# A change to a kernel

A Trainium2 kernel in Tile. Each change is traced through the code before it is run; then its result is given, and at the end why.

## The inputs

From the reference program:

~~~python
D_MODEL = 1024
BATCH = 1
SEQ = 1024
DEPTH = 2
GRID_W = 64
CTX_LEN = 256
N_MIXERS = 2
MIXER_ATTN = 0
MIXER_POOL = 1
N_HEADS = 8
HEAD_DIM = 64
V_DIM = 2 * HEAD_DIM
QK_WIDTH = N_HEADS * 2 * HEAD_DIM
V_WIDTH = N_HEADS * V_DIM
ROPE_BASE = 10000.0
ROPE_PAIRS_PER_AXIS = HEAD_DIM // 4
POOL_WINDOWS = (2, 4, 8, 16)
N_POOL_GROUPS = len(POOL_WINDOWS)
POOL_GROUP = D_MODEL // N_POOL_GROUPS
D_FF = -(-8 * D_MODEL // (3 * 256)) * 256
Q_BLOCK = 128
ALPHA = (2.0 * DEPTH) ** 0.25
BETA = (8.0 * DEPTH) ** -0.25
LN_EPS = 1e-5
N_MOD = 6
N_ATTN_LAYERS = (DEPTH + 1) // 2
N_POOL_LAYERS = DEPTH // 2
kernel_name = "hybrid_diffattn_pool_dit_backbone"
_drawn_inputs = setup_inputs
def setup_inputs(seed: int = 0) -> dict:
    key = jax.random.key(seed)
    ks = jax.random.split(key, 16)
    D = D_MODEL
    f32 = jnp.float32
    return {
        "x": jax.random.normal(ks[0], (BATCH, SEQ, D), f32),
        "c": jax.random.normal(ks[1], (BATCH, D), f32),
        "ctx": jax.random.normal(ks[2], (BATCH, CTX_LEN, D), f32),
        "c_ctx": jax.random.normal(ks[3], (D,), f32),
        "w_mod": jax.random.normal(ks[4], (DEPTH, D, N_MOD * D), f32) * (0.5 * D ** -0.5),
        "b_mod": jax.random.normal(ks[5], (DEPTH, N_MOD * D), f32) * 0.01,
        "ln_g": 1.0 + 0.02 * jax.random.normal(ks[6], (DEPTH, 2, D), f32),
        "ln_b": 0.02 * jax.random.normal(ks[7], (DEPTH, 2, D), f32),
        "attn_w_qkv": jax.random.normal(ks[8], (N_ATTN_LAYERS, D, QK_WIDTH + QK_WIDTH + V_WIDTH), f32) * D ** -0.5,
        "attn_lambda": 0.1 * jax.random.normal(ks[9], (N_ATTN_LAYERS, 4, HEAD_DIM), f32),
        "attn_subln_g": 1.0 + 0.02 * jax.random.normal(ks[10], (N_ATTN_LAYERS, V_DIM), f32),
        "attn_w_o": jax.random.normal(ks[11], (N_ATTN_LAYERS, V_WIDTH, D), f32) * (V_WIDTH ** -0.5 * BETA),
        "pool_w": jax.random.normal(ks[12], (N_POOL_LAYERS, N_POOL_GROUPS, POOL_GROUP, POOL_GROUP), f32) * (POOL_GROUP ** -0.5 * BETA),
        "pool_scale": 0.5 + 0.05 * jax.random.normal(ks[13], (N_POOL_LAYERS, D), f32),
        "ffn_w_in": jax.random.normal(ks[14], (DEPTH, D, 2 * D_FF), f32) * D ** -0.5,
        "ffn_w_out": jax.random.normal(ks[15], (DEPTH, D_FF, D), f32) * (D_FF ** -0.5 * BETA),
    }
def setup_inputs(seed=0):
    import zlib
    import numpy as np
    out = dict(_drawn_inputs(seed))
    spreads = {}
    factors = {'ctx': 5.329, 'b_mod': 8.0, 'attn_lambda': 8.0, 'attn_subln_g': 33.722, 'pool_scale': 8.0}
    for name, (base, spread) in spreads.items():
        noise = np.random.default_rng([zlib.crc32(name.encode()), seed]).standard_normal(out[name].shape)
        drawn = base * np.exp(spread * noise) if base else spread * noise
        out[name] = __import__('jax').numpy.asarray(drawn.astype(out[name].dtype))
    for name, factor in factors.items():
        out[name] = (out[name] * factor).astype(out[name].dtype)
    return out
~~~

## The kernel

This version passes the check below. Parts that the changes do not touch are left out, as marked.

~~~python
import math
from contextlib import ExitStack
import numpy as np
import concourse.bass as bass
import concourse.tile as tile
from concourse import mybir
from concourse.masks import make_identity
from concourse._compat import with_exitstack
F32 = mybir.dt.float32
F32R = mybir.dt.float32r
AF = mybir.ActivationFunctionType
ALU = mybir.AluOpType
AX = mybir.AxisListType
PSUM = bass.MemoryType.PSUM
DRAM = bass.MemoryType.DRAM
P = 128
D = 1024
KT = D // P
T = 1024
CTX = 256
TA = T + CTX
NH = 8
HD = 64
NTT = TA // P
FF = 2816
NFF = FF // P
DEPTH = 2
ALPHA = (2.0 * DEPTH) ** 0.25
EPS = 1e-5
LAM_INIT = 0.8 - 0.6 * math.exp(0.0)
QSCALE = HD ** -0.5
WINDOWS = (2, 4, 8, 16)
GRID_W = 64
ROPE_BASE = 10000.0
@with_exitstack
def backbone(ctx: ExitStack, tc: tile.TileContext, a: dict, out: bass.AP):
    nc = tc.nc
    V, S, G, PE, SP = nc.vector, nc.scalar, nc.gpsimd, nc.tensor, nc.sync
    const = ctx.enter_context(tc.tile_pool(name="const", bufs=1))
    def ctile(shape, name, dt=F32):
        return const.tile(shape, dt, name=name, tag=name)
    def sub_hi(out_ap, full, hi):
        V.tensor_tensor(out_ap, full, hi.bitcast(F32), ALU.subtract)
    c_sb = ctile([P, KT, 2], "c_sb")
    SP.dma_start(c_sb, a["cond"])
    ident = ctile([P, P], "ident")
# ... lines 47 to 54 stand in the diff
    S.activation(sc_sb, c_sb, AF.Silu)
    bmod = ctile([P, 2, 48], "bmod")
    lng = ctile([P, 4, KT], "lng")
    lnb = ctile([P, 4, KT], "lnb")
    subg = ctile([P, 1], "subg")
# ... lines 60 to 69 stand in the diff
        SP.dma_start(pscale, a["pscale"])
        SP.dma_start(lamv, a["lam"].partition_broadcast(P))
        prod = ctile([P, 2, HD], "lamprod")
        V.tensor_tensor(prod[:, 0, :], lamv[:, 0, :], lamv[:, 1, :], ALU.mult)
        V.tensor_tensor(prod[:, 1, :], lamv[:, 2, :], lamv[:, 3, :], ALU.mult)
        ls = ctile([P, 2], "lamsum")
        V.reduce_sum(ls, prod, axis=AX.X)
        le = ctile([P, 2], "lamexp")
        S.activation(le, ls, AF.Exp)
        V.scalar_tensor_tensor(neglam, le[:, 1:2], -LAM_INIT, le[:, 0:1], ALU.add, ALU.subtract)
    dram = ctx.enter_context(tc.tile_pool(name="dram", bufs=1, space=DRAM))
# ... lines 81 to 87 stand in the diff
            SP.dma_start(wt, a["w_mod"][l, k2 * 2 * P:(k2 + 1) * 2 * P, b * 512:(b + 1) * 512]
                         .rearrange("(k p) f -> p k f", p=P))
# ... lines 90 to 152 stand in the diff
                    wh, wl = parts[k]
                    PE.matmul(ps, lhsT=hT_hi[:, k, ts_], rhs=wh, start=(k == 0), stop=False)
                    PE.matmul(ps, lhsT=hT_hi[:, k, ts_], rhs=wl, start=False, stop=False)
# ... lines 156 to 269 stand in the diff
            SP.dma_start(kk.bitcast(F32), k_d[g][2 * hl:2 * hl + 2].rearrange("m s f d t -> (s f d) m t"))
            qds = []
            for c in range(2):
                qd = pb.tile([P, 2, 2, 512], F32R, name="qd", tag="qd", bufs=3)
                for m in range(2):
                    for r in range(2):
                        SP.dma_start(qd[r * 64:(r + 1) * 64, m].bitcast(F32),
                                     q_d[g][2 * hl + m, :, :, :, c * 512:(c + 1) * 512]
                                     .rearrange("s f d t -> (f d) s t"))
                qds.append(qd)
# ... lines 280 to 297 stand in the diff
    psL = ctx.enter_context(tc.tile_pool(name="psL", bufs=4, space=PSUM, reuse_waits="tile"))
    def bank():
        return psM.tile([P, 512], F32, name="mm", tag="mm")
    def lbank():
        return psL.tile([P, 512], F32, name="ln", tag="ln")
    zT = pz.tile([P, KT, T], F32, name="zT", tag="zT")
    hh = [None, None]
    def ln_rows(t, dst):
        t0 = t * P
        st = pf.tile([P, 2, 6], F32, name="st", tag="st", bufs=4)
        pp = []
        for hf in range(2):
            p_ = lbank()
            for j in range(4):
                PE.transpose(p_[:, j * P:(j + 1) * P], zT[:, hf * 4 + j, t0:t0 + P], ident)
            V.bn_stats(st[:, hf, :], p_)
            pp.append(p_)
        mv = pf.tile([P, 2], F32, name="mv", tag="mv", bufs=4)
        V.bn_aggr(mv, st.rearrange("p a b -> p (a b)"))
        V.tensor_scalar(mv[:, 1:2], mv[:, 1:2], EPS / (ALPHA * ALPHA), None, ALU.add)
        G.tensor_tensor(mv[:, 1:2], mv[:, 1:2], mhalf[:, 0:1], ALU.pow)
        nb = pf.tile([P, 1], F32, name="nb", tag="nb", bufs=4)
        V.tensor_scalar(nb, mv[:, 0:1], mv[:, 1:2], -1.0, ALU.mult, ALU.mult)
        for hf in range(2):
            S.activation(dst[:, hf * 512:(hf + 1) * 512], pp[hf], AF.Identity, bias=nb, scale=mv[:, 1:2])
    def ln_to_ffn(c, li, mA, mB):
        rows = []
        for t in range(4):
            xn = pf.tile([P, D], F32, name="xn", tag="a_hi", bufs=5)
            ln_rows(4 * c + t, xn)
            rows.append(xn)
        hh[c] = halves(c, "h")
        cs = slice(c * 512, (c + 1) * 512)
        for k in range(KT):
            p_ = lbank()
            for t in range(4):
                PE.transpose(p_[:, t * P:(t + 1) * P], rows[t][:, k * P:(k + 1) * P], ident)
            hf_ = pf.tile([P, 512], F32, name="hf", tag="sg_", bufs=2)
            V.tensor_scalar(hf_, p_, mA[:, k:k + 1], mB[:, k:k + 1], ALU.mult, ALU.add)
            S.copy(hh[c][0][:, k, :], hf_)
            sub_hi(hh[c][1][:, k, :], hf_, hh[c][0][:, k, :])
            S.activation(zT[:, k, cs], p_, AF.Identity, bias=lnb[:, li, k:k + 1], scale=lng[:, li, k:k + 1])
    def ln_mod_vectors(li, l, sh, sc):
        shv, scv = modv[l][:, sh * 8:sh * 8 + 8], modv[l][:, sc * 8:sc * 8 + 8]
        A = ctile([P, KT], f"A{li}")
        B = ctile([P, KT], f"B{li}")
        t1 = ctile([P, KT], f"t{li}")
        V.tensor_scalar(t1, scv, 1.0, None, ALU.add)
        V.tensor_tensor(A, t1, lng[:, li, :], ALU.mult)
        V.tensor_tensor(B, t1, lnb[:, li, :], ALU.mult)
        V.tensor_tensor(B, B, shv, ALU.add)
        return A, B
    def gate_vector(l, gi, name):
        gt = ctile([P, KT], name)
        V.tensor_scalar(gt, modv[l][:, gi * 8:gi * 8 + 8], 1.0 / ALPHA, None, ALU.mult)
        return gt
    def split_in(src):
        wr = pf.tile([P, KT, P], F32, name="wir", tag="wir", bufs=2)
        SP.dma_start(wr, src)
        wh = pf.tile([P, KT, P], F32R, name="wih", tag="wih", bufs=4)
        wl = pf.tile([P, KT, P], F32R, name="wil", tag="wil", bufs=4)
        S.copy(wh, wr)
        sub_hi(wl, wr, wh)
        return wh, wl
    def mm3(p_, wh, wl, xh, xl, first, last):
        PE.matmul(p_, lhsT=wh, rhs=xh, start=first, stop=False)
        PE.matmul(p_, lhsT=wh, rhs=xl, start=False, stop=False)
        PE.matmul(p_, lhsT=wl, rhs=xh, start=False, stop=last)
    def accumulate(d, c, p_, gate):
        cs = slice(c * 512, (c + 1) * 512)
        V.scalar_tensor_tensor(zT[:, d, cs], p_, gate[:, d:d + 1], zT[:, d, cs], ALU.mult, ALU.add)
    for k in range(KT):
        SP.dma_start(zT[:, k, :], a["xT"][k * P:(k + 1) * P, :])
    g1 = gate_vector(0, 2, "g1_0")
    A0, B0 = ln_mod_vectors(0, 0, 3, 4)
    g2 = gate_vector(0, 5, "g2_0")
    for c in range(2):
        for d in range(KT):
            wh, wl = split_in(a["w_o"][d])
            p_ = bank()
            for h in range(NH):
                mm3(p_, wh[:, h, :], wl[:, h, :], on[c][0][:, h, :], on[c][1][:, h, :], h == 0, h == NH - 1)
            accumulate(d, c, p_, g1)
        ln_to_ffn(c, 0, A0, B0)
    def ffn(l, gate, beside=None, after=None):
        groups = [2, 4, 4, 4, 4, 4]
        j0 = 0
        for gi, n in enumerate(groups):
            at = [(pf.tile([P, T], F32R, name="a_hi", tag="a_hi", bufs=5),
                   pf.tile([P, T], F32R, name="a_lo", tag="a_lo", bufs=5)) for _ in range(n)]
            def inp(i, c, w):
                cs = slice(c * 512, (c + 1) * 512)
                gu = []
                for s in range(2):
                    wh, wl = w[s]
                    p_ = bank()
                    for k in range(KT):
                        mm3(p_, wh[:, k, :], wl[:, k, :], hh[c][0][:, k, :], hh[c][1][:, k, :],
                            k == 0, k == KT - 1)
                    gu.append(p_)
                sg_ = pf.tile([P, 512], F32, name="sg_", tag="sg_", bufs=2)
                S.activation(sg_, gu[0], AF.Silu)
                V.tensor_tensor(sg_, gu[1], sg_, ALU.mult)
                S.copy(at[i][0][:, cs], sg_)
                sub_hi(at[i][1][:, cs], sg_, at[i][0][:, cs])
            def weights(i):
                return [split_in(a["w_in"][l, j0 + i, :, s]) for s in range(2)]
            if gi == 0:
                ws = [weights(i) for i in range(n)]
# ... lines 407 to 409 left out
            else:
                for i in range(n):
                    w = weights(i)
                    if beside is not None:
# ... lines 414 to 416 left out
            def outp(d, cset):
                wr = pf.tile([P, 4, P], F32, name="wpr", tag="wpr", bufs=2)
                SP.dma_start(wr[:, 0:n], a["w_out"][l, d, :, j0:j0 + n, :])
                wh = pf.tile([P, 4, P], F32R, name="wph", tag="wph", bufs=3)
                wl = pf.tile([P, 4, P], F32R, name="wpl", tag="wpl", bufs=3)
                S.copy(wh[:, 0:n], wr[:, 0:n])
                sub_hi(wl[:, 0:n], wr[:, 0:n], wh[:, 0:n])
                for c in cset:
                    cs = slice(c * 512, (c + 1) * 512)
                    p_ = bank()
                    for i in range(n):
                        mm3(p_, wh[:, i, :], wl[:, i, :], at[i][0][:, cs], at[i][1][:, cs], i == 0, i == n - 1)
# ... lines 429 to 439 left out
    def ln_to_pool(c):
        xr[c] = phh.tile([P, 4, D], F32, name=f"xr{c}", tag=("h_hi1", "h_lo1")[c])
        for t in range(4):
            ln_rows(4 * c + t, xr[c][:, t, :])
    ffn(0, g2, beside=lambda j: gemv_half(pf, psL, "ln", 1, j - 3, ("sg_", "wir"), (2, 2)) if 3 <= j < 15 else None,
        after=ln_to_pool)
    A1, B1 = ln_mod_vectors(1, 1, 0, 1)
    g1p = gate_vector(1, 2, "g1_1")
    V.tensor_tensor(g1p, g1p, pscale, ALU.mult)
    A2, B2 = ln_mod_vectors(2, 1, 3, 4)
    g2b = gate_vector(1, 5, "g2_1")
    NT = T // P
    zero_r = ctile([P, 512], "zero_r", F32R)
    V.memset(zero_r.bitcast(F32), 0.0)
    for c in range(2):
        cs = slice(c * 512, (c + 1) * 512)
        for g in range(4):
            wr = pf.tile([P, 2, 256], F32, name="pwr", tag="wpr", bufs=2)
            SP.dma_start(wr, a["pool_w"][g].rearrange("(i p) o -> p i o", p=P))
            wh = pf.tile([P, 2, 256], F32R, name="pwh", tag="wph", bufs=3)
            wl = pf.tile([P, 2, 256], F32R, name="pwl", tag="wpl", bufs=3)
            S.copy(wh, wr)
            sub_hi(wl, wr, wh)
            band = pf.tile([P, 3, P + 16], F32, name="band", tag="wpr", bufs=2)
            SP.dma_start(band, a["band"][g])
            ph = pf.tile([P, 2, 512], F32R, name="ph", tag="a_lo", bufs=5)
            pl_ = pf.tile([P, 2, 512], F32R, name="pl_", tag="a_lo", bufs=5)
            for i in range(2):
                k = 2 * g + i
                ks = slice(k * P, (k + 1) * P)
                px = lbank()
                for t in range(4):
                    PE.transpose(px[:, t * P:(t + 1) * P], xr[c][:, t, ks], ident)
                S.activation(zT[:, k, cs], px, AF.Identity, bias=lnb[:, 1, k:k + 1], scale=lng[:, 1, k:k + 1])
                pd = lbank()
                PE.matmul(pd, lhsT=zero_r[:, 0:P], rhs=zero_r, start=True, stop=False)
                tiles = [t for t in range(4 * c - 1, 4 * c + 5) if 0 <= t < NT]
                for n_, t in enumerate(tiles):
                    lo_ = max(t * P - 8, c * 512)
                    hi_ = min(t * P + P + 8, (c + 1) * 512)
                    kind = 0 if t == 0 else (2 if t == NT - 1 else 1)
                    PE.matmul(pd[:, lo_ - c * 512:hi_ - c * 512], lhsT=xr[t // 4][:, t % 4, ks],
                              rhs=band[:, kind, lo_ - t * P + 8:hi_ - t * P + 8],
                              start=False, stop=(n_ == len(tiles) - 1))
                S.activation(ph[:, i, :], pd, AF.Copy, scale=A1[:, k:k + 1])
                V.scalar_tensor_tensor(pl_[:, i, :], pd, A1[:, k:k + 1], ph[:, i, :].bitcast(F32),
                                       ALU.mult, ALU.subtract)
            for o in range(2):
                p_ = bank()
                for i in range(2):
                    os_ = slice(o * P, (o + 1) * P)
                    mm3(p_, wh[:, i, os_], wl[:, i, os_], ph[:, i, :], pl_[:, i, :], i == 0, i == 1)
                accumulate(2 * g + o, c, p_, g1p)
        ln_to_ffn(c, 2, A2, B2)
    gb = []
    def last_norm(c):
        if c == 0:
            gb.append(phh.tile([P, 2, D], F32, name="gb", tag="h_lo0"))
            SP.dma_start(gb[0], a["lnlast"].partition_broadcast(P))
        xo = phh.tile([P, 4, D], F32, name="xo", tag=f"h_hi{c}")
        for t in range(4):
            xn = xo[:, t, :]
            ln_rows(4 * c + t, xn)
            V.tensor_tensor(xn, xn, gb[0][:, 0, :], ALU.mult)
            V.tensor_tensor(xn, xn, gb[0][:, 1, :], ALU.add)
            SP.dma_start(out[(4 * c + t) * P:(4 * c + t + 1) * P, :], xn)
    ffn(1, g2b, after=last_norm)
def _rope_tables():
    pairs = HD // 4
    rows = T // GRID_W
    row = np.repeat(np.arange(rows, dtype=np.float32), GRID_W)
    col = np.tile(np.arange(GRID_W, dtype=np.float32), rows)
    inv = np.power(np.float32(ROPE_BASE), -np.arange(pairs, dtype=np.float32) / np.float32(pairs)).astype(np.float32)
    ang = np.concatenate([row[:, None] * inv, col[:, None] * inv], axis=-1)
    return [np.ascontiguousarray(np.tile(f(ang).T, (4, 1)), np.float32) for f in (np.cos, np.sin)]
def _bands():
    r = np.zeros((4, P, 3, P + 16), np.float32)
    for kind, tile_ in enumerate((0, 3, T // P - 1)):
        for g, w in enumerate(WINDOWS):
            for j in range(P + 16):
                t = tile_ * P + j - 8
                if not 0 <= t < T:
                    continue
                lo, hi = max(t - w // 2, 0), min(t + w - w // 2, T)
                for s in range(max(lo, tile_ * P), min(hi, (tile_ + 1) * P)):
                    r[g, s - tile_ * P, kind, j] = np.float32(1.0) / np.float32(hi - lo)
                if tile_ * P <= t < (tile_ + 1) * P:
                    r[g, t - tile_ * P, kind, j] -= np.float32(1.0)
    return r
def kernel(**inputs):
    import concourse.bacc as _bacc
    from concourse.bass_utils import run_bass_kernel_spmd as _run
    f = {k: np.asarray(v) for k, v in inputs.items()}
    cosT, sinT = _rope_tables()
    lay = np.ascontiguousarray
    def featv(v):
        return lay(v.reshape(v.shape[:-1] + (v.shape[-1] // P, P)))
    w_qkv = f["attn_w_qkv"][0].reshape(KT, P, 3, D)
    w_qk = w_qkv[:, :, 0:2].reshape(KT, P, 2, 4, 4, 2, 32).transpose(2, 3, 5, 1, 0, 4, 6).reshape(2, 4, 2, P, KT, P)
    arrays = {
        "xT": lay(f["x"][0].T),
# ... lines 541 to 546 stand in the diff
        "lnlast": lay(np.stack([f["ln_g"][1, 1], f["ln_b"][1, 1]])),
        "subg": lay(f["attn_subln_g"][0].reshape(P, 1)),
        "pscale": lay(f["pool_scale"][0].reshape(KT, P).T),
        "lam": lay(f["attn_lambda"][0]),
        "cosT": cosT,
        "sinT": sinT,
        "band": _bands(),
        "w_qk": lay(w_qk),
        "w_v": lay(w_qkv[:, :, 2].reshape(KT, P, 2, 512).transpose(2, 1, 0, 3)),
        "w_o": lay(f["attn_w_o"][0].reshape(NH, P, KT, P).transpose(2, 1, 0, 3)),
        "pool_w": lay(f["pool_w"][0]),
        "w_in": lay(f["ffn_w_in"].reshape(2, KT, P, 2, NFF, P).transpose(0, 4, 2, 3, 1, 5)),
        "w_out": lay(f["ffn_w_out"].reshape(2, NFF, P, KT, P).transpose(0, 3, 2, 1, 4)),
    }
    nc = _bacc.Bacc("TRN2", target_bir_lowering=False, num_devices=1)
    aps = {n: nc.dram_tensor(f"in_{n}", v.shape, mybir.dt.from_np(v.dtype), kind="ExternalInput").ap()
           for n, v in arrays.items()}
    o = nc.dram_tensor("out_0", (T, D), F32, kind="ExternalOutput").ap()
    with tile.TileContext(nc) as tc:
        backbone(tc, aps, o)
    r = _run(nc, [{f"in_{n}": v for n, v in arrays.items()}], core_ids=[0])
    return r.results[0]["out_0"].reshape(1, T, D)
~~~

## The check

Each version is built for the chip and then run in the instruction-level simulator with its race detector on. The run must end, and the outputs must be finite and agree with the reference within bounds. A version can fail by a data race, a semaphore race, a deadlock, NaN or inf, wrong values, a read of memory that it has not written, or a refusal by the build. The simulator fills memory that was never written with NaN and refuses most reads of bytes that still belong to an earlier tile. Tile gives a tile its slot at its first write; tiles of one tag take their slots in the order in which the code first writes them, while other ready work may be reordered; a deadlock over slots is found when the kernel is built.

## Change 1, to the kernel above

~~~diff
--- before.py
+++ after.py
@@ -47,8 +47,6 @@
     make_identity(nc, ident)
     ones_f = ctile([P, P], "ones_f")
     V.memset(ones_f, 1.0)
-    ones_r = ctile([P, P], "ones_r", F32R)
-    V.tensor_copy(ones_r, ones_f)
     mhalf = ctile([P, 4], "mhalf")
     V.memset(mhalf, -0.5)
     sc_sb = ctile([P, KT, 2], "sc_sb")
@@ -60,10 +58,9 @@
     pscale = ctile([P, KT], "pscale")
     lamv = ctile([P, 4, HD], "lamv")
     neglam = ctile([P, 1], "neglam")
-    mod1 = ctile([P, 16, 2], "mod1")
+    modx = ctile([P, 16], "modx")
     modv = [ctile([P, 48], f"modv{l}") for l in range(2)]
     def small_loads():
-        SP.dma_start(bmod, a["bmod"])
         SP.dma_start(lng, a["lng"])
         SP.dma_start(lnb, a["lnb"])
         SP.dma_start(subg, a["subg"])
@@ -81,7 +78,7 @@
     q_d = [dram.tile([4, 2, 2, 32, T], F32, name=f"q_d{g}", tag=f"q_d{g}") for g in range(4)]
     k_d = [dram.tile([4, 2, 2, 32, TA], F32, name=f"k_d{g}", tag=f"k_d{g}") for g in range(4)]
     v_d = [dram.tile([4, P, NTT, P], F32, name=f"v_d{g}", tag=f"v_d{g}") for g in range(2)]
-    def gemv_half(pool, psum, pstag, l, b, tags, bufs):
+    def gemv_half(pool, psum, pstag, l, b, tags, bufs, j=0):
         acc = pool.tile([P, 512], F32, name="gacc", tag=tags[0], bufs=bufs[0])
         for k2 in range(KT // 2):
             wt = pool.tile([P, 2, 512], F32, name="gw", tag=tags[1], bufs=bufs[1])
@@ -90,63 +87,34 @@
             for i in range(2):
                 k = 2 * k2 + i
                 if k == 0:
-                    V.tensor_scalar(acc, wt[:, i, :], sc_sb[:, 0, 0:1], None, ALU.mult)
+                    V.tensor_scalar(acc, wt[:, i, :], sc_sb[:, 0, j:j + 1], None, ALU.mult)
                 else:
-                    V.scalar_tensor_tensor(acc, wt[:, i, :], sc_sb[:, k, 0:1], acc, ALU.mult, ALU.add)
-        pg = psum.tile([P, 4], F32, name="pg", tag=pstag)
+                    V.scalar_tensor_tensor(acc, wt[:, i, :], sc_sb[:, k, j:j + 1], acc, ALU.mult, ALU.add)
+        pg = psum.tile([P, 4, P], F32, name="pg", tag=pstag)
         for i in range(4):
-            PE.matmul(pg[:, i:i + 1], lhsT=acc[:, i * P:(i + 1) * P], rhs=ones_f[:, 0:1], start=True, stop=True)
-        V.tensor_tensor(modv[l][:, b * 4:(b + 1) * 4], pg, bmod[:, l, b * 4:(b + 1) * 4], ALU.add)
+            PE.matmul(pg[:, i, :], lhsT=acc[:, i * P:(i + 1) * P], rhs=ones_f, start=True, stop=True)
+        V.tensor_tensor((modx if j else modv[l])[:, b * 4:(b + 1) * 4], pg[:, :, 0], bmod[:, l, b * 4:(b + 1) * 4], ALU.add)
     with ExitStack() as actx:
         pa = actx.enter_context(tc.tile_pool(name="pa", bufs=1, reuse_waits="tile"))
         psA = actx.enter_context(tc.tile_pool(name="psA", bufs=8, reuse_waits="tile", space=PSUM))
-        rows = [psA.tile([P, 512], F32, name="mm", tag="mm") for _ in range(4)]
-        for k in range(KT):
-            for b in range(2):
-                wm = pa.tile([P, D], F32, name="wm", tag="wr", bufs=3)
-                SP.dma_start(wm, a["w_mod"][0, k * P:(k + 1) * P, b * D:(b + 1) * D])
-                for n in range(2):
-                    PE.matmul(rows[2 * b + n][0:2, :], lhsT=sc_sb[:, k, :], rhs=wm[:, n * 512:(n + 1) * 512],
-                              start=(k == 0), stop=(k == KT - 1))
-        small_loads()
-        tp = psA.tile([P, 16, 2], F32, name="tp", tag="mm")
-        for n in range(4):
-            rs = pa.tile([2, 512], F32, name="rs", tag="ta", bufs=2)
-            S.copy(rs, rows[n][0:2, :])
-            for b in range(4):
-                PE.transpose(tp[:, n * 4 + b, :], rs[:, b * P:(b + 1) * P], ident[0:2, 0:2])
-        V.tensor_tensor(mod1, tp, bmod[:, 0, 0:16].unsqueeze(2).broadcast_to([P, 16, 2]), ALU.add)
-        V.tensor_scalar(mod1[:, 8:16, :], mod1[:, 8:16, :], 1.0, None, ALU.add)
-        hT_hi = pa.tile([P, KT, TA], F32R, name="hT_hi", tag="hT_hi")
-        hT_lo = pa.tile([P, KT, TA], F32R, name="hT_lo", tag="hT_lo")
-        for k in range(KT):
-            xk = pa.tile([P, TA], F32, name="xk", tag="xk", bufs=2)
-            SP.dma_start(xk[:, 0:CTX], a["ctxT"][k * P:(k + 1) * P, :])
-            SP.dma_start(xk[:, CTX:TA], a["xT"][k * P:(k + 1) * P, :])
-            for (lo_t, hi_t, j) in ((0, CTX, 1), (CTX, TA, 0)):
-                sl = slice(lo_t, hi_t)
-                V.tensor_scalar(xk[:, sl], xk[:, sl], mod1[:, 8 + k, j:j + 1], mod1[:, k, j:j + 1],
-                                ALU.mult, ALU.add)
-            S.copy(hT_hi[:, k, :], xk)
-            sub_hi(hT_lo[:, k, :], xk, hT_hi[:, k, :])
-        cosT = pa.tile([P, T], F32, name="cosT", tag="cosT")
-        sinT = pa.tile([P, T], F32, name="sinT", tag="sinT")
-        SP.dma_start(cosT, a["cosT"])
-        SP.dma_start(sinT, a["sinT"])
         def split_w(shape, src):
-            wr = pa.tile(shape, F32, name="wr", tag="wr", bufs=3)
+            wr = pa.tile(shape, F32, name="wr", tag="wr", bufs=2)
             SP.dma_start(wr, src)
-            wh = pa.tile(shape, F32R, name="wh", tag="wh", bufs=5)
-            wl = pa.tile(shape, F32R, name="wl", tag="wl", bufs=5)
+            wh = pa.tile(shape, F32R, name="wh", tag="wh", bufs=6)
+            wl = pa.tile(shape, F32R, name="wl", tag="wl", bufs=6)
             S.copy(wh, wr)
             sub_hi(wl, wr, wh)
             return wh, wl
-        def project_v(g):
+        def weights_v(g):
             parts = []
             for k2 in range(KT // 2):
                 wh, wl = split_w([P, 2, 512], a["w_v"][g, :, 2 * k2:2 * k2 + 2, :])
                 parts += [(wh[:, 0, :], wl[:, 0, :]), (wh[:, 1, :], wl[:, 1, :])]
-            for tt in range(NTT):
+            return parts
+        def project_v(g, parts):
+            for tt in list(range(2, NTT)) + [0, 1]:
+                if tt in (4, 7):
+                    between()
                 ts_ = slice(tt * P, (tt + 1) * P)
                 ps = psA.tile([P, 512], F32, name="mm", tag="mm")
                 for k in range(KT):
@@ -156,114 +124,205 @@
                     PE.matmul(ps, lhsT=hT_lo[:, k, ts_], rhs=wh, start=False, stop=(k == KT - 1))
                 vt = pa.tile([P, 4, P], F32, name="vt", tag="vt", bufs=3)
                 S.copy(vt, ps.rearrange("p (h e) -> p h e", e=P))
-                SP.dma_start(v_d[g][:, :, tt].rearrange("h p e -> p h e"), vt)
-        def project_qk(kind, g):
-            w = [split_w([P, KT, P], a["w_qk"][kind, g, s]) for s in range(2)]
+                S.dma_start(v_d[g][:, :, tt].rearrange("h p e -> p h e"), vt)
+        def mm3(ps, w, k, t0, n):
+            wh, wl = w
+            hi, lo = hT_hi[:, k, t0:t0 + n], hT_lo[:, k, t0:t0 + n]
+            PE.matmul(ps[:, 0:n], lhsT=wh[:, k, :], rhs=hi, start=(k == 0), stop=False)
+            PE.matmul(ps[:, 0:n], lhsT=wh[:, k, :], rhs=lo, start=False, stop=False)
+            PE.matmul(ps[:, 0:n], lhsT=wl[:, k, :], rhs=hi, start=False, stop=(k == KT - 1))
+        def weights_qk(kind, g):
+            return [split_w([P, KT, P], a["w_qk"][kind, g, s]) for s in range(2)]
+        def finish_qk(kind, g, t0, n, pp):
             dst = (q_d, k_d)[kind][g]
-            spans = [(CTX, 512), (CTX + 512, 512)]
-            if kind == 1:
-                spans = [(0, CTX)] + spans
+            ot = pa.tile([P, 2, 2, 512], F32R, name="ot", tag="ot", bufs=2)
+            for s in range(2):
+                hi, lo = ot[:, 0, s, 0:n], ot[:, 1, s, 0:n]
+                if t0 < CTX:
+                    S.copy(hi, pp[s][:, 0:n])
+                    sub_hi(lo, pp[s][:, 0:n], hi)
+                    continue
+                cs = slice(t0 - CTX, t0 - CTX + n)
+                ta = pa.tile([P, 512], F32, name="ta", tag="ta", bufs=2)
+                tb = pa.tile([P, 512], F32, name="tb", tag="tb", bufs=2)
+                V.tensor_tensor(ta, pp[s], cosT[:, cs], ALU.mult)
+                V.tensor_tensor(tb, pp[1 - s], sinT[:, cs], ALU.mult)
+                G.tensor_tensor(ta, ta, tb, ALU.subtract if s == 0 else ALU.add)
+                if kind == 0:
+                    S.activation(hi, ta, AF.Copy, scale=QSCALE)
+                    V.scalar_tensor_tensor(lo, ta, QSCALE, hi.bitcast(F32), ALU.mult, ALU.subtract)
+                else:
+                    S.copy(hi, ta)
+                    sub_hi(lo, ta, hi)
+            tsl = slice(t0 - (CTX if kind == 0 else 0), t0 - (CTX if kind == 0 else 0) + n)
+            for m in range(4):
+                S.dma_start(dst[m, :, :, :, tsl].rearrange("s f d t -> d s f t"),
+                            ot[m * 32:(m + 1) * 32, :, :, 0:n].bitcast(F32))
+        SPANS = [(CTX, 512), (CTX + 512, 512), (0, CTX)]
+        def project_qk(kind, g, spans, w):
             for (t0, n) in spans:
                 pp = []
                 for s in range(2):
-                    wh, wl = w[s]
                     ps = psA.tile([P, 512], F32, name="mm", tag="mm")
                     for k in range(KT):
-                        hi, lo = hT_hi[:, k, t0:t0 + n], hT_lo[:, k, t0:t0 + n]
-                        PE.matmul(ps[:, 0:n], lhsT=wh[:, k, :], rhs=hi, start=(k == 0), stop=False)
-                        PE.matmul(ps[:, 0:n], lhsT=wh[:, k, :], rhs=lo, start=False, stop=False)
-                        PE.matmul(ps[:, 0:n], lhsT=wl[:, k, :], rhs=hi, start=False, stop=(k == KT - 1))
+                        mm3(ps, w[s], k, t0, n)
                     pp.append(ps)
-                ot = pa.tile([P, 2, 2, 512], F32R, name="ot", tag="ot", bufs=2)
-                for s in range(2):
-                    hi, lo = ot[:, 0, s, 0:n], ot[:, 1, s, 0:n]
-                    if t0 < CTX:
-                        S.copy(hi, pp[s][:, 0:n])
-                        sub_hi(lo, pp[s][:, 0:n], hi)
-                        continue
-                    cs = slice(t0 - CTX, t0 - CTX + n)
-                    ta = pa.tile([P, 512], F32, name="ta", tag="ta", bufs=2)
-                    tb = pa.tile([P, 512], F32, name="tb", tag="tb", bufs=2)
-                    V.tensor_tensor(ta, pp[s], cosT[:, cs], ALU.mult)
-                    V.tensor_tensor(tb, pp[1 - s], sinT[:, cs], ALU.mult)
-                    G.tensor_tensor(ta, ta, tb, ALU.subtract if s == 0 else ALU.add)
-                    if kind == 0:
-                        S.activation(hi, ta, AF.Copy, scale=QSCALE)
-                        V.scalar_tensor_tensor(lo, ta, QSCALE, hi.bitcast(F32), ALU.mult, ALU.subtract)
-                    else:
-                        S.copy(hi, ta)
-                        sub_hi(lo, ta, hi)
-                tsl = slice(t0 - (CTX if kind == 0 else 0), t0 - (CTX if kind == 0 else 0) + n)
-                for m in range(4):
-                    SP.dma_start(dst[m, :, :, :, tsl].rearrange("s f d t -> d s f t"),
-                                 ot[m * 32:(m + 1) * 32, :, :, 0:n].bitcast(F32))
-        steps = [("v", 0), (1, 0), (0, 0), (1, 1), (0, 1), ("v", 1), (1, 2), (0, 2), (1, 3), (0, 3)]
-        gem = list(range(4, 12))
-        for si, (kind, g) in enumerate(steps):
-            if kind == "v":
-                project_v(g)
+                finish_qk(kind, g, t0, n, pp)
+                between()
+        def modulated(k, xk, sc, sh, t0, n):
+            S.activation(xk, xk, AF.Identity, scale=sc, bias=sh)
+            S.copy(hT_hi[:, k, t0:t0 + n], xk)
+            G.tensor_tensor(hT_lo[:, k, t0:t0 + n], xk, hT_hi[:, k, t0:t0 + n].bitcast(F32), ALU.subtract)
+        hT_hi = pa.tile([P, KT, TA], F32R, name="hT_hi", tag="hT_hi")
+        hT_lo = pa.tile([P, KT, TA], F32R, name="hT_lo", tag="hT_lo")
+        banks = [[psA.tile([P, 512], F32, name="mm", tag="mm") for _ in range(2)] for _ in range(3)]
+        def modulate_latents(k):
+            wm = pa.tile([P, KT, 256], F32, name="wm", tag="ot", bufs=2)
+            SP.dma_start(wm, a["w_mod0"][k])
+            xk = pa.tile([P, T], F32, name="xk", tag="xk", bufs=2)
+            SP.dma_start(xk, a["xT"][k * P:(k + 1) * P, :])
+            acc = pa.tile([P, 2, 256], F32, name="acc", tag="gacc", bufs=2)
+            for i in range(KT):
+                if i < 2:
+                    V.tensor_scalar(acc[:, i, :], wm[:, i, :], sc_sb[:, i, 0:1], None, ALU.mult)
+                else:
+                    V.scalar_tensor_tensor(acc[:, i % 2, :], wm[:, i, :], sc_sb[:, i, 0:1], acc[:, i % 2, :],
+                                           ALU.mult, ALU.add)
+            V.tensor_tensor(acc[:, 0, :], acc[:, 0, :], acc[:, 1, :], ALU.add)
+            pm = psA.tile([P, 2, P], F32, name="pm", tag="mm")
+            for i in range(2):
+                PE.matmul(pm[:, i, :], lhsT=acc[:, 0, i * P:(i + 1) * P], rhs=ones_f, start=True, stop=True)
+            sh, sc = modv[0][:, k:k + 1], modv[0][:, 8 + k:9 + k]
+            V.tensor_tensor(sh, pm[:, 0, 0:1], bmod[:, 0, k:k + 1], ALU.add)
+            V.scalar_tensor_tensor(sc, pm[:, 1, 0:1], 1.0, bmod[:, 0, 8 + k:9 + k], ALU.add, ALU.add)
+            modulated(k, xk, sc, sh, CTX, T)
+        for k in range(KT + 2):
+            if k < KT:
+                modulate_latents(k)
+            if k == 0:
+                SP.dma_start(bmod, a["bmod"])
+            if k == 1:
+                wk = weights_qk(1, 0)
+                wq = weights_qk(0, 0)
+                first = [(1, wk, 0), (1, wk, 1), (0, wq, 0)]
+            if k >= 2:
+                for (kind, w, c), pp in zip(first, banks):
+                    for s in range(2):
+                        mm3(pp[s], w[s], k - 2, *SPANS[c])
+        small_loads()
+        cosT = pa.tile([P, T], F32, name="cosT", tag="cosT")
+        sinT = pa.tile([P, T], F32, name="sinT", tag="sinT")
+        SP.dma_start(cosT, a["cosT"])
+        SP.dma_start(sinT, a["sinT"])
+        for (kind, w, c), pp in zip(first, banks):
+            finish_qk(kind, 0, *SPANS[c], pp)
+        def context():
+            V.tensor_scalar(modx[:, 8:16], modx[:, 8:16], 1.0, None, ALU.add)
+            for k in range(KT):
+                xk = pa.tile([P, CTX], F32, name="xk", tag="xk", bufs=2)
+                SP.dma_start(xk, a["ctxT"][k * P:(k + 1) * P, :])
+                modulated(k, xk, modx[:, 8 + k:9 + k], modx[:, k:k + 1], 0, CTX)
+        rest = [(b, 1) for b in range(4)] + [None] + [(b, 0) for b in range(4, 12)]
+        def between():
+            if rest:
+                v = rest.pop(0)
+                if v is None:
+                    context()
+                else:
+                    gemv_half(pa, psA, "mm", 0, v[0], ("gacc", "gw"), (2, 2), v[1])
+        steps = [(0, 0, SPANS[1:2]), (0, 1, SPANS[0:2]), (0, 2, SPANS[0:2]), (2, 0, None), (1, 1, SPANS),
+                 (1, 2, SPANS), (2, 1, None), (1, 3, SPANS), (0, 3, SPANS[0:2]), (1, 0, SPANS[2:])]
+        def weights(kind, g):
+            return weights_v(g) if kind == 2 else weights_qk(kind, g)
+        w = wq
+        for si, (kind, g, spans) in enumerate(steps):
+            nxt = weights(*steps[si + 1][0:2]) if si + 1 < len(steps) else None
+            if kind == 2:
+                project_v(g, w)
             else:
-                project_qk(kind, g)
-            if si >= 1 and gem:
-                gemv_half(pa, psA, "mm", 0, gem.pop(0), ("gacc", "gw"), (1, 2))
+                project_qk(kind, g, spans, w)
+            w = nxt
     phh = ctx.enter_context(tc.tile_pool(name="phh", bufs=1, side="right", reuse_waits="tile"))
     def halves(c, name):
         return (phh.tile([P, KT, 512], F32R, name=f"{name}_hi{c}", tag=f"h_hi{c}"),
                 phh.tile([P, KT, 512], F32R, name=f"{name}_lo{c}", tag=f"h_lo{c}"))
     sg = ctile([P, 1], "sg")
     V.tensor_scalar(sg, subg, 1.0 - LAM_INIT, None, ALU.mult)
-    epsP = ctile([P, 1], "epsP")
-    V.memset(epsP, EPS)
-    mean_f = ctile([P, P], "mean_f")
-    V.memset(mean_f, 1.0 / P)
     on = [halves(c, "on") for c in range(2)]
     with ExitStack() as bctx:
         pb = bctx.enter_context(tc.tile_pool(name="pb", bufs=1, reuse_waits="tile"))
         psB = bctx.enter_context(tc.tile_pool(name="psB", bufs=1, space=PSUM, reuse_waits="tile"))
         def misc(shape):
             return psB.tile(shape, F32, name="misc", tag="misc", bufs=2)
-        def scores(h, c, qi, kk, qd):
-            es = []
-            sm = pb.tile([P, 2], F32, name="sm", tag="sm", bufs=3)
-            for m in range(2):
+        class Tile:
+            def __init__(self, h, t, kk, qd, vv):
+                self.h, self.t, self.kk, self.qd, self.vv = h, t, kk, qd, vv
+                self.e, self.sm = [None, None], [None, None]
+            def score(self, m):
                 ps = psB.tile([P, 1536], F32, name=f"s{m}", tag=f"s{m}")
+                q0 = (self.t % 4) * P
                 for (lo_, hi_) in ((0, 512), (512, 1024), (1024, 1280)):
                     for s in range(2):
-                        PE.matmul(ps[:, lo_:hi_], lhsT=qd[:, m, s, qi * P:(qi + 1) * P], rhs=kk[:, m, lo_:hi_],
+                        PE.matmul(ps[:, lo_:hi_], lhsT=self.qd[:, m, s, q0:q0 + P], rhs=self.kk[:, m, lo_:hi_],
                                   start=(s == 0), stop=(s == 1))
                 mx = pb.tile([P, 1], F32, name="mx", tag="mx", bufs=4)
                 V.tensor_reduce(mx, ps[:, 0:TA], axis=AX.X, op=ALU.max, negate=True)
-                e = pb.tile([P, TA], F32, name=f"e{m}", tag=f"e{m}", bufs=2)
-                S.activation(e, ps[:, 0:TA], AF.Exp, bias=mx, accum_out=sm[:, m:m + 1])
-                es.append(e)
-            V.reciprocal(sm, sm)
-            G.tensor_scalar(es[1], es[1], sm[:, 1:2], neglam, ALU.mult, ALU.mult)
-            V.scalar_tensor_tensor(es[0], es[0], sm[:, 0:1], es[1], ALU.mult, ALU.add)
-            return es[0]
-        def transpose_a(at, qi, e):
-            for kb in range(0, NTT, 4):
-                n = min(4, NTT - kb)
-                pt = misc([P, 4, P])
-                for j in range(n):
-                    PE.transpose(pt[:, j, :], e[:, (kb + j) * P:(kb + j + 1) * P], ident)
-                S.copy(at[:, kb:kb + n, qi * P:(qi + 1) * P], pt[:, 0:n, :])
-        def finish_chunk(h, c, at, vv):
-            av = misc([P, 512])
-            for kb in range(NTT):
-                PE.matmul(av, lhsT=vv[:, kb, :], rhs=at[:, kb, :], start=(kb == 0), stop=(kb == NTT - 1))
-            o = pb.tile([P, 512], F32, name="o", tag="o", bufs=2)
-            V.tensor_copy(o, av)
-            sq = pb.tile([P, 512], F32, name="sq", tag="sq", bufs=2)
-            G.tensor_tensor(sq, o, o, ALU.mult)
-            ms = misc([P, 512])
-            PE.matmul(ms, lhsT=mean_f, rhs=sq, start=True, stop=True)
-            rs = pb.tile([P, 512], F32, name="rs", tag="sq", bufs=2)
-            S.activation(rs, ms, AF.Identity, bias=epsP)
-            G.tensor_tensor(rs, rs, mhalf[:, 0:1].broadcast_to([P, 512]), ALU.pow)
-            V.scalar_tensor_tensor(o, o, sg, rs, ALU.mult, ALU.mult)
-            S.copy(on[c][0][:, h, :], o)
-            sub_hi(on[c][1][:, h, :], o, on[c][0][:, h, :])
-        pend = None
+                sm = pb.tile([P, 1], F32, name=f"sm{m}", tag=f"sm{m}", bufs=4)
+                e = pb.tile([P, TA], F32, name=f"e{m}", tag=f"e{m}", bufs=3)
+                S.activation(e, ps[:, 0:TA], AF.Exp, bias=mx, accum_out=sm)
+                V.reciprocal(sm, sm)
+                if m == 0:
+                    G.tensor_scalar(e, e, sm, 1.0, ALU.mult, ALU.mult)
+                else:
+                    V.tensor_scalar(sm, sm, neglam, None, ALU.mult)
+                self.e[m], self.sm[m] = e, sm
+            def combine(self):
+                V.scalar_tensor_tensor(self.e[0], self.e[1], self.sm[1], self.e[0], ALU.mult, ALU.add)
+            def transpose(self, kbs):
+                if kbs[0] == 0:
+                    self.at = pb.tile([P, NTT, P], F32, name="at", tag="at", bufs=3)
+                for kb in kbs:
+                    n = min(4, NTT - kb)
+                    pt = misc([P, 4, P])
+                    for j in range(n):
+                        PE.transpose(pt[:, j, :], self.e[0][:, (kb + j) * P:(kb + j + 1) * P], ident)
+                    S.copy(self.at[:, kb:kb + n, :], pt[:, 0:n, :])
+            def values(self):
+                av = misc([P, P])
+                for kb in range(NTT):
+                    PE.matmul(av, lhsT=self.at[:, kb, :], rhs=self.vv[:, kb, :], start=(kb == 0), stop=(kb == NTT - 1))
+                sq = pb.tile([P, P], F32, name="sq", tag="sq", bufs=2)
+                rs = pb.tile([P, 1], F32, name="rs", tag="rs", bufs=2)
+                self.o = pb.tile([P, P], F32, name="o", tag="o", bufs=6)
+                V.tensor_copy(self.o, av)
+                S.activation(sq, self.o, AF.Square, accum_out=rs)
+                G.tensor_scalar(rs, rs, 1.0 / P, EPS, ALU.mult, ALU.add)
+                G.tensor_tensor(rs, rs, mhalf[:, 0:1], ALU.pow)
+                G.tensor_scalar(self.o, self.o, rs, 1.0, ALU.mult, ALU.mult)
+        def gather(tiles):
+            h, c = tiles[0].h, tiles[0].t // 4
+            pt = misc([P, 512])
+            for i, t in enumerate(tiles):
+                PE.transpose(pt[:, i * P:(i + 1) * P], t.o, ident)
+            S.activation(on[c][0][:, h, :], pt, AF.Copy, scale=sg)
+            V.scalar_tensor_tensor(on[c][1][:, h, :], pt, sg, on[c][0][:, h, :].bitcast(F32), ALU.mult, ALU.subtract)
+        seq = []
+        def step(i):
+            n = len(seq)
+            if i < n:
+                seq[i].score(0)
+            if 1 <= i <= n:
+                seq[i - 1].combine()
+            if 2 <= i <= n + 1:
+                seq[i - 2].transpose((0, 4))
+            if i < n:
+                seq[i].score(1)
+            if 2 <= i <= n + 1:
+                seq[i - 2].transpose((8,))
+            if 3 <= i <= n + 2:
+                seq[i - 3].values()
+            if i >= 7 and (i - 7) % 4 == 0:
+                gather(seq[i - 7:i - 3])
         for h in range(NH):
             g, hl = h // 2, h % 2
             kk = pb.tile([P, 2, TA], F32R, name="kk", tag="kk", bufs=2)
@@ -280,18 +339,11 @@
                 if c == 0:
                     vv = pb.tile([P, NTT, P], F32, name="vv", tag="vv", bufs=2)
                     SP.dma_start(vv, v_d[h // 4][h % 4])
-            for c in range(2):
-                at = pb.tile([P, NTT, 512], F32, name="at", tag="at", bufs=2)
-                for qi in range(4):
-                    e = scores(h, c, qi, kk, qds[c])
-                    if pend is not None:
-                        pend()
-                    def post(h=h, c=c, qi=qi, at=at, vv=vv, e=e):
-                        transpose_a(at, qi, e)
-                        if qi == 3:
-                            finish_chunk(h, c, at, vv)
-                    pend = post
-        pend()
+            for t in range(8):
+                seq.append(Tile(h, t, kk, qds[t // 4], vv))
+                step(len(seq) - 1)
+        for i in range(len(seq), len(seq) + 4):
+            step(i)
     pz = ctx.enter_context(tc.tile_pool(name="pz", bufs=1, side="right", reuse_waits="tile"))
     pf = ctx.enter_context(tc.tile_pool(name="pf", bufs=1, reuse_waits="tile"))
     psM = ctx.enter_context(tc.tile_pool(name="psM", bufs=4, space=PSUM, reuse_waits="tile"))
@@ -541,6 +593,7 @@
         "ctxT": lay(f["ctx"][0].T),
         "cond": lay(np.stack([f["c"][0].reshape(KT, P), f["c_ctx"].reshape(KT, P)]).transpose(2, 1, 0)),
         "w_mod": lay(f["w_mod"]),
+        "w_mod0": lay(f["w_mod"][0, :, 0:2 * D].reshape(KT, P, 2, KT, P).transpose(3, 1, 0, 2, 4).reshape(KT, P, KT, 256)),
         "bmod": lay(featv(f["b_mod"]).transpose(2, 0, 1)),
         "lng": lay(featv(f["ln_g"].reshape(4, D)).transpose(2, 0, 1)),
         "lnb": lay(featv(f["ln_b"].reshape(4, D)).transpose(2, 0, 1)),
~~~

### Trace

1. Hunks in order.
 - Constants: `ones_r` goes; `mod1` becomes `modx` [P,16]; `SP.dma_start(bmod, a["bmod"])` leaves `small_loads`.
 - `gemv_half`: gains `j`; `pg` becomes [P,4,P], with rhs the full `ones_f`.
 - Phase A: the row GEMV goes, replaced by `modulate_latents(k)` (tags `ot`, `xk`, `gacc`, `mm`), six early `banks`, a `k` loop over 10 trips with a `bmod` load inside, `context`, `between`, new `steps`. `wr` goes from 3 to 2 buffers, `wh`/`wl` from 5 to 6. Stores move to the ACT queue.
 - Phase B: `epsP` and `mean_f` go; class `Tile`, `gather` and `step` come in (tags `sm0/1`, `e0/1` bufs 3, `at` bufs 3, `sq`, `rs`, `o` bufs 6, `misc`).
 - Host: `w_mod0`.

2. Removed names. `ones_r`, `epsP` and `mean_f` have no reader in the printed new code. `ones_f` is written by `V.memset(ones_f, 1.0)` before its use. The left-out FFN lines cannot be checked for these names.

3. `gemv_half`. `pg` is 4*128*4 = 2048 bytes, one bank. Four matmuls with `start=True` write disjoint columns. The Trainium skill's page "PSUM — Partial Sum Buffer" says `first_mm` clears bits and not data, so columns 0..127 keep their sums while later quarters are written, and no quarter accumulates again. `pg[:, :, 0]` yields [P,4], matching `bmod[:, l, b*4:(b+1)*4]`. One PSUM operand only. This closes, provided `bmod` is loaded by then.

4. `w_mod0` layout. (1024, 2048) is reshaped to [ki, p, half, ko, c], and transpose(3,1,0,2,4) gives [ko, p, ki, half, c], then (8,128,8,256). `a["w_mod0"][k]` is [128,8,256], as `wm` is. Columns 0..127 are the shift of output block k, 128..255 the scale. `acc` collects even i in row 0 and odd i in row 1, both initialised at i = 0 and 1. `pm[:, 0, 0:1]` is the shift and `pm[:, 1, 0:1]` the scale, to which 1.0 is added. The numbers match the old `mod1`.

5. Who writes `bmod` before its first read? Trip k = 0 of `for k in range(KT + 2)` first calls `modulate_latents(0)`. Its body issues the DMAs of `wm` and `xk`, the eight VectorE accumulations, the add, the two matmuls, and then `V.tensor_tensor(sh, pm[:, 0, 0:1], bmod[:, 0, k:k + 1], ALU.add)`, followed by the `sc` line reading `bmod[:, 0, 8:9]`. Only after the call returns does `if k == 0: SP.dma_start(bmod, a["bmod"])` appear.
 Is there an earlier load? The old one in `small_loads` is deleted, and `small_loads()` is called after the loop anyway. The tile creation `bmod = ctile([P, 2, 48], "bmod")` writes nothing. The constants hunk and the lines around it contain no other load. The two reads at k = 0 therefore stand before any write of `bmod` in the code.

6. Could reordering rescue it? Dependencies follow the order in which instructions are traced. The reads at k = 0 precede the DMA, so the relation is write-after-read: the DMA is held behind the reads, never the reads behind the DMA. SP being idle early does not help. Trips k = 1..7 are traced after the DMA and read good bytes. For k = 0, `bmod` has not even had the first write by which it gets its slot. The read is of bytes never written. If it went ahead, NaN would enter `modv[0][:, 0:1]` and `[:, 8:9]`, then `hT_hi[:, 0, CTX:]` and every latent projection.

7. PSUM in phase A. `banks` are first written at k = 2, after pm(0), pm(1), pm(2). From there six slots are held and pm(3)..pm(7) rotate in two. `finish_qk` for all three frees the six before project_qk needs more. No cycle.

8. `wh` slots. wk 2 + wq 2; step 0 prefetches (0,1): 6 live. The next prefetch reuses wk, finished in the loop and never needed after it. Step 2 holds 2 and prefetches four V pairs: 6. Step 3 holds 4 and prefetches 2: 6. Each request fits once the weights before `w` are done.

9. `between`. `rest` has 4 + 1 + 8 = 13 entries. Calls: 1, 2, 2, so `context` is the 5th, at the end of step (0,2). The first reader of columns 0..255 is `project_v(0)` at tt = 0,1, later, then (1,1) with SPANS[2]. Steps give 1+2+2+2+3+3 = 13 by (1,2). `modx` is filled by four calls before `context`. Closed.

10. SBUF, phase A: hT 81920, wh/wl 49152, wr 8192, xk 8192, cos/sin 8192, ot 16384, vt 6144, ta/tb 8192, gacc 4096, gw 8192: 198656 bytes. Constants add roughly 6 to 7 KiB. The limit in the SBUF page of the Trainium skill, about 208 KiB, leaves some 7 KiB.

11. Phase B pipeline. i = 0 only scores. At i = 3: score tile 3, combine 2, transpose 1, values 0. `e0` of tile 3 takes tile 0's slot, whose last read was `transpose((8,))` at i = 2. At i = 7, `values` makes o(4), then `gather(seq[0:4])`; five of six `o` slots live. At i = 64..67 the tail runs combine 63, transposes 62 and 63, values 61, 62, 63, and at i = 67, (67-7)%4 = 0 gathers seq[60:64]. PSUM is 3 + 3 + 2 banks.

12. Phase B operands. `at` as lhsT and `vv` as rhs give [query, feature]; `gather` transposes back to [feature, query], where `sg` is per partition, as before. `accum_out=rs` precedes the GpSimd chain on SBUF only. `neglam` is written in `small_loads`, traced before. No fault here.

13. Weighing. One fault was found, and it holds on every schedule: the `sh` and `sc` lines of `modulate_latents(0)` read `bmod` before the only statement that fills it. It is met near the start of the kernel. NaN on the way would be its consequence, and how a read of a tile before its first write is reported is not shown; the forecast is a read of memory never written.

Verdict before the run: it reads memory that it has not written, or goes out of bounds (chance of passing: 4 in 100).

### Result

The version read memory that it had not written, or went out of bounds.

~~~text
RuntimeError: Attempt to read data for sbuf tensor bmod_71 (id: 11) accessed memory that's uninitialized
~~~

## Trying a fix

Step 5 found this fault. `bmod_71` in the message is the tile `bmod`, uninitialized when trip `k = 0` calls `modulate_latents(0)` ahead of the only load. The repair must trace that load first; swapping the two `if` blocks does so.

~~~diff
--- before.py
+++ after.py
@@ -198,8 +198,8 @@
             modulated(k, xk, sc, sh, CTX, T)
         for k in range(KT + 2):
+            if k == 0:
+                SP.dma_start(bmod, a["bmod"])
             if k < KT:
                 modulate_latents(k)
-            if k == 0:
-                SP.dma_start(bmod, a["bmod"])
             if k == 1:
                 wk = weights_qk(1, 0)
~~~

With the load traced first, the `sh` and `sc` lines at `k = 0` depend on its write, and every later reader of `bmod` follows it too. No tile, byte or buffer count changes, so the space total stays. `modx`, `cosT` and `neglam` are all written before their readers. The risk left is a second fault in the new pipeline of phase B, which the early stop may have hidden; the counts traced there close, so a pass is likely. Chance of passing: 88 in 100.

The patched version passed the check.

The pass confirms that tracing the load ahead of `modulate_latents(0)` cures the fault, and that the early stop hid no second one; the patched version was not run on a chip. The load waits for no extra instruction, and every other part of the change stays. Given up is only the place of the loads of `wm` and `xk` for block 0 ahead of it in SP's issue order. A load placed right after the line `bmod = ctile([P, 2, 48], "bmod")` would serve too; it cannot stand beside the load of `c_sb` as the code is, because `bmod` is created only after that.

## Why change 1 failed

The deciding rule comes from Tile's dependency tracking: a read is ordered only behind writes traced before it, so a load traced after a read waits for that read and cannot feed it. Before the change, `small_loads()` stood ahead of the `mod1` add, the first reader of `bmod` then, so the load fed it.

A chip would be harmed too (not run): shift and scale of the first feature block would use leftover bytes.

The trace in hindsight. The forecast was right. Step 5 decided it by placing both k = 0 reads before the only load, and step 6 correctly ruled out a rescue by reordering. Recounted and confirmed: 198656 bytes in phase A, 13 `rest` entries against 1+2+2+2+3+3 calls, 3 + 3 + 2 banks, and the final gather at i = 67. Step 13 left open how an unwritten tile is reported; the result shows a refused read, not NaN in the outputs. Step 2 could not check the left-out FFN lines, and step 10 used an estimate for the constants; the patched version keeps those parts and meets no refusal.

To carry over. When a change moves a constant's load out of a setup helper and into a loop that reads it, check that on the first trip the load is traced before the first read; later trips being served proves nothing about trip 0.
